# A change to a kernel

A Trainium2 kernel in raw Bass. Each change is traced through the code before it is run; then its result is given, and at the end why.

## The inputs

From the reference program:

~~~python
D_MODEL = 2048
BATCH = 1
SEQ = 256
DEPTH = 2
DEC_BATCH = 8
DEC_SEQ = 4
PAST_LEN = 1024
PAGE_SIZE = 128
D_MIX = 2 * D_MODEL
SSD_WIDTH = D_MIX // 2
SSD_HEAD_DIM = 64
SSD_HEADS = SSD_WIDTH // SSD_HEAD_DIM
SSD_GROUPS = 4
SSD_STATE = 128
SSD_CONV = 4
SSD_CHUNK = 128
SSD_CONV_CH = SSD_WIDTH + 2 * SSD_GROUPS * SSD_STATE
ATT_WIDTH = D_MIX // 4
HEAD_DIM = 64
N_Q_HEADS = ATT_WIDTH // HEAD_DIM
N_KV_HEADS = 4
Q_PER_KV = N_Q_HEADS // N_KV_HEADS
WINDOW = 128
ATT_BLOCK = 128
ROPE_THETA = 10000.0
W_BUF = min(WINDOW, PAST_LEN)
SC_WIDTH = D_MIX // 4
SC_CONV = 3
PLE_DIM = 256
EPS = 1e-6
IN_SIZES = (SSD_WIDTH, SSD_CONV_CH, SSD_HEADS,
            ATT_WIDTH, N_KV_HEADS * HEAD_DIM, N_KV_HEADS * HEAD_DIM, ATT_WIDTH,
            SC_WIDTH, SC_WIDTH, SC_WIDTH, SC_WIDTH)
N_IN = sum(IN_SIZES)
kernel_name = "hybrid_ssd_swa_shortconv_step"
_drawn_inputs = setup_inputs
def setup_inputs(seed: int = 0) -> dict:
    key = jax.random.key(seed)
    ks = jax.random.split(key, 24)
    f32 = jnp.float32
    nrm = lambda k, shape, scale: jax.random.normal(k, shape, f32) * scale
    dt0 = jnp.exp(jax.random.uniform(ks[16], (DEPTH, SSD_HEADS), f32, math.log(1e-3), math.log(1e-1)))
    return {
        "x_prompt": nrm(ks[0], (BATCH, SEQ, D_MODEL), 1.0),
        "x_sample": nrm(ks[1], (DEC_BATCH, DEC_SEQ, D_MODEL), 1.0),
        "p_prompt": nrm(ks[2], (DEPTH, BATCH, SEQ, PLE_DIM), 1.0),
        "p_sample": nrm(ks[3], (DEPTH, DEC_BATCH, DEC_SEQ, PLE_DIM), 1.0),
        "state_ssd_conv": nrm(ks[4], (DEPTH, DEC_BATCH, SSD_CONV - 1, SSD_CONV_CH), 1.0),
        "state_ssm": nrm(ks[5], (DEPTH, DEC_BATCH, SSD_HEADS, SSD_HEAD_DIM, SSD_STATE), 0.1),
        "cache_k": nrm(ks[6], (DEPTH, DEC_BATCH, W_BUF, N_KV_HEADS, HEAD_DIM), 1.0),
        "cache_v": nrm(ks[7], (DEPTH, DEC_BATCH, W_BUF, N_KV_HEADS, HEAD_DIM), 1.0),
        "state_sc_conv": nrm(ks[8], (DEPTH, DEC_BATCH, SC_CONV - 1, SC_WIDTH), 1.0),
        "w_in": nrm(ks[9], (DEPTH, D_MODEL, N_IN), D_MODEL ** -0.5),
        "w_out": nrm(ks[10], (DEPTH, D_MIX, D_MODEL), D_MIX ** -0.5),
        "norm_pre": 1.0 + nrm(ks[11], (DEPTH, D_MODEL), 0.02),
        "norm_post": 1.0 + nrm(ks[12], (DEPTH, D_MODEL), 0.02),
        "ssd_conv_w": nrm(ks[13], (DEPTH, SSD_CONV, SSD_CONV_CH), SSD_CONV ** -0.5),
        "ssd_conv_b": nrm(ks[14], (DEPTH, SSD_CONV_CH), 0.02),
        "ssd_a_log": jnp.log(jax.random.uniform(ks[15], (DEPTH, SSD_HEADS), f32, 1.0, 16.0)),
        "ssd_dt_bias": dt0 + jnp.log(-jnp.expm1(-dt0)),
        "ssd_d": 1.0 + nrm(ks[17], (DEPTH, SSD_HEADS), 0.02),
        "ssd_norm": 1.0 + nrm(ks[18], (DEPTH, SSD_WIDTH), 0.02),
        "attn_sinks": nrm(ks[19], (DEPTH, N_Q_HEADS), 0.5),
        "sc_conv_w": nrm(ks[20], (DEPTH, SC_CONV, SC_WIDTH), SC_CONV ** -0.5),
        "ple_proj": nrm(ks[21], (DEPTH, PLE_DIM, D_MODEL), PLE_DIM ** -0.5),
        "ple_gate": nrm(ks[22], (DEPTH, D_MODEL, D_MODEL), D_MODEL ** -0.5),
    }
def setup_inputs(seed=0):
    import zlib
    import numpy as np
    out = dict(_drawn_inputs(seed))
    spreads = {}
    factors = {'norm_post': 3.053, 'ssd_d': 4.681, 'ssd_norm': 2.895, 'attn_sinks': 25.593}
    for name, (base, spread) in spreads.items():
        noise = np.random.default_rng([zlib.crc32(name.encode()), seed]).standard_normal(out[name].shape)
        drawn = base * np.exp(spread * noise) if base else spread * noise
        out[name] = __import__('jax').numpy.asarray(drawn.astype(out[name].dtype))
    for name, factor in factors.items():
        out[name] = (out[name] * factor).astype(out[name].dtype)
    return out
~~~

## The kernel

This version passes the check below. Parts that the changes do not touch are left out, as marked.

~~~python
from contextlib import ExitStack
import concourse.bass as bass
from concourse import mybir
F32 = mybir.dt.float32
F32R = mybir.dt.float32r
ALU = mybir.AluOpType
ACT = mybir.ActivationFunctionType
AX = mybir.AxisListType
P = 128
DEPTH = 2
DM = 2048
KT = DM // P
# ... lines 13 to 15 left out
T = NPR + NSM
G = 4
HG = 8
HD = 64
NST = 128
GW = HG * HD
EPS = 1e-6
BLK = P
UNIT = KT * BLK
HALF = UNIT // 2
RING = 6
DTW = KT * 32 + 96
NEW_STATES = {19: ((0, "T1", 5), (1, "A0", 8)), 20: ((2, "A1", 7), (3, "T0", 6))}
LATE_STATES = {0: ((4, "A0", 9), (5, "A1", 8)), 1: ((6, "T0", 7), (7, "T1", 7))}
PRE_U = 4
GRP_U = 22
OUT_U0 = PRE_U + G * GRP_U
OUT_U = 2 * KT
# ... lines 34 to 44 stand in the diff
C_TRI = C_ID + P
C_ONE = C_TRI + T
C_SEQ = C_ONE + P
C_SEL = C_SEQ + NB
C_EPS = C_SEL + 32
NCONST = C_EPS + 2
# ... lines 51 to 57 left out
CW = FW - 3
SW_IN = 2 + NPR + NB * (2 + NS)
SW = SW_IN - 2
def hybrid_step(nc, wts, wdt, x0, p_t, npre, npost, gpar, dtpar, s0_t, kc_t, vc_t, cs_in, sc_in, consts, masks, resets,
                xs, kout, vout, kold, vold, conv_out, scv_out, ssm_p, ssm_s):
    ctx = ExitStack()
    with ctx:
        def sem(name):
            return ctx.enter_context(nc.semaphore(name))
        def sb(name, cols, dt=F32):
            return ctx.enter_context(nc.sbuf_tensor(name, [P, cols], dt))
        raw_names = ExitStack()
        RAW = [raw_names.enter_context(nc.sbuf_tensor(f"raw{i}", [P, HALF], F32)) for i in range(RING)]
# ... lines 71 to 73 left out
        HHI = sb("h_hi", KT * T, F32R)
        HLO = sb("h_lo", KT * T, F32R)
        YX = sb("y_or_x", 2 * KT * T)
        CST = sb("cst", NCONST)
# ... lines 78 to 84 left out
        TH = [sb(f"tanh{i}", CW) for i in range(2)]
# ... lines 86 to 91 left out
        RA = sb("rs_a", T)
# ... lines 93 to 96 left out
        ONE = sb("ln_warm", 1)
# ... lines 98 to 101 left out
        WK_N = 15360
# ... lines 103 to 105 left out
        def cut(n, restart=None):
# ... lines 107 to 121 left out
        HEAVY = at[0]
# ... lines 123 to 132 left out
        LATE = at[0]
# ... lines 134 to 151 left out
        DT0 = cut(T, HEAVY + 2400)
# ... lines 153 to 160 left out
        assert at[0] <= LATE
        KTT = cut(2 * T, LATE).rearrange("p (t n) -> p t n", n=T)
        KSW = cut(2 * T).rearrange("p (t n) -> p t n", n=T)
        VTT = cut(2 * T).rearrange("p (t n) -> p t n", n=T)
        VT = cut(2 * 3 * P).rearrange("p (t n) -> p t n", t=2)
        post = ctx.enter_context(ExitStack())
# ... lines 167 to 176 stand in the diff
        TRI = CST[:, C_TRI:C_TRI + T]
        TGV = TG[:, :].rearrange("p (c v h) -> p c v h", c=3, v=3)
        MAIN = [ctx.enter_context(nc.psum_tensor(f"main{i}", [P, 512], F32)) for i in range(2)]
        class Bank:
            def __init__(self, name, pre, grp, post_):
                self.t = ctx.enter_context(nc.psum_tensor(name, [P, 512], F32))
                self.full, self.free = sem(name + "_full"), sem(name + "_free")
                self.pre, self.grp, self.per = pre, grp, pre + G * grp + post_
            def in_pre(self, L, n):
                return L * self.per + (n + 1)
            def in_grp(self, L, g, n):
# ... lines 188 to 198 stand in the diff
        bank_free = [sem(f"main_free{i}") for i in range(2)]
        const_in, layer_in, dtw_in, xres_in, p_in = (sem(n) for n in ("const_in", "layer_in", "dtw_in", "xres_in", "p_in"))
        x_first = [sem(f"x_first{j}") for j in range(4)]
        x_most, x_final, x_stored, x_slab0 = (sem(n) for n in ("x_most", "x_final", "x_stored", "x_slab0"))
        x_out, x_sq, x_added = sem("x_out"), sem("x_sq"), sem("x_added")
# ... lines 204 to 217 left out
        th_ready, th_used = sem("th_ready"), sem("th_used")
# ... lines 219 to 237 left out
        def wait_alone(eng, name, s, v):
            eng.wait_ge(s, v)
            eng.sem_inc(passed[name], 1)
        def unit(L, k):
# ... lines 242 to 251 stand in the diff
        def it(L, g, per=1, n=0):
            return L * (G * per) + g * per + (n + 1)
        def smp(ap, w=NS):
# ... lines 255 to 260 left out
        block = ctx.enter_context(nc.Block())
        @block.sync
        def _(sp):
            def load_unit(u):
# ... lines 265 to 272 stand in the diff
                             wdt[L].rearrange("p (k c) -> p k c", c=P)[:, 0:n, 0:32]).then_inc(dtw_in, 16)
                sp.dma_start(DTRAW[:, n * 32:DTW], wdt[L][:, n * P:KT * P]).then_inc(dtw_in, 16)
            for j in range(4):
                c0 = j * 4 * T
                sp.dma_start(YX[:, c0:c0 + 4 * T], x0[:, c0:c0 + 4 * T]).then_inc(x_first[j], 16)
            sp.dma_start(CST[:, :], consts).then_inc(const_in, 16)
            for L in range(0, DEPTH):
# ... lines 280 to 283 left out
                sp.wait_ge(x_final, L + 1)
                sp.dma_start(NRM[:, 0:KT], npre[L]).then_inc(layer_in, 16)
                sp.dma_start(NRM[:, KT:2 * KT], npost[L]).then_inc(layer_in, 16)
                sp.dma_start(DTP[0:32, 0:2], dtpar[L]).then_inc(layer_in, 16)
                sp.dma_start(RST[0:32, :], resets).then_inc(layer_in, 16)
                load_unit(unit(L, 3))
                for g in range(0, G):
                    for k in range(GRP_U):
                        load_unit(gunit(L, g, k))
                        if k == (1 if g else 2):
                            if L + g > 0:
                                sp.wait_ge(y_sq, it(L, g - 1, 3, 2))
                            sp.wait_ge(s1_stored, L * (G * 16) + g * 16 + 16)
                            sp.wait_ge(k_stored, L * 32 + 32)
                            sp.wait_ge(tok_ready, L + 1)
                            for r in range(2):
                                sp.dma_start(KCUR[64 * r:64 * r + 64, :], kout[L, g]).then_inc(att_in, 16)
                            sp.dma_start(KC[0:64, :], kc_t[L, g]).then_inc(att_in, 16)
                            sp.dma_start(MSK, masks).then_inc(msk_in, 16)
                        if k == 3:
                            sp.wait_ge(v_stored, L * 128 + 128)
                            sp.dma_start(VC, vc_t[L, g].rearrange("w (b d) -> w b d", d=HD)).then_inc(val_in, 16)
                            v_g = vout[L, g]
                            sp.dma_start(VCUR[:, 0:2, :], v_g[0:NPR].rearrange("(c p) d -> p c d", p=P)).then_inc(val_in, 16)
                            sp.dma_start(VCUR[0:NSM, 2, :], v_g[NPR:T]).then_inc(val_in, 16)
                        if k == 4:
                            sp.wait_ge(ssd_done, it(L, g))
                            sp.wait_ge(conv_saved, L * (G * 6) + g * 6 + 2)
                            sp.dma_start(GP[:, :], gpar[L, g]).then_inc(gp_in, 16)
                            sp.dma_start(CSI[:, :], cs_in[L, g]).then_inc(sin_in, 16)
                            sp.dma_start(SCI[:, :], sc_in[L, g]).then_inc(sin_in, 16)
                        if 15 <= k < 19:
                            i = k - 15
                            if i == 0:
                                sp.wait_ge(att_done, it(L, g))
# ... lines 319 to 322 left out
                for m in range(1, KT // 2):
                    for k in range(4):
                        load_unit(L * LAYER_U + m * 4 + (OUT_U0 + k))
                        if m == 3 and k == 1 and L + 1 < DEPTH:
                            sp.wait_ge(state_stored, L * (G * 16) + (G * 16 + 16))
                            load_dt(L + 1)
                        if m == 1 and k == 1:
                            sp.wait_ge(y_lo, L * 16 + 16)
                            sp.wait_ge(x_slab0, 16)
                            sp.wait_ge(x_stored, L * 32 + 32)
                            sp.dma_start(PRAW, p_t[L]).then_inc(p_in, 16)
                            sp.dma_start(YX[:, 0:2 * T], xs[L][:, 0:2 * T]).then_inc(xres_in, 16)
                    sp.dma_start(YX[:, bass.ds(m * (2 * T), 2 * T)], xs[L][:, bass.ds(m * (2 * T), 2 * T)]).then_inc(xres_in, 16)
                for k in range(2):
                    load_unit(unit(L, PLE_U0 + k))
                for m in range(0, KT // 2):
                    for k in range(2):
                        load_unit(L * LAYER_U + m * 2 + (GATE_U0 + k))
        @block.tensor
        def _(pe):
# ... lines 343 to 349 stand in the diff
                mm(out, w_hi, x_lo_, start=False, stop=False)
# ... lines 351 to 357 stand in the diff
                    wait_half(u, k)
                    last = product(MAIN[b][:, 0:T], u, k, HHI, HLO, k, k == 0, k == KT - 1)
                    if k % 8 == 7:
                        last.then_inc(halves_used, 1)
            for b in bank_free:
                pe.sem_inc(b, 1)
            for bk in SIDE:
                pe.sem_inc(bk.free, 1)
            wait(const_in, 16)
            for L in range(0, DEPTH):
                wait(xsq_sum, L + 1)
                wait(T0.free, T0.in_pre(L, 0))
                mm(T0.t[:, 0:T], ONES, SQ[:, :], start=True, stop=True).then_inc(T0.full, 1)
# ... lines 371 to 386 stand in the diff
                    mm(T1.t[:, 0:T], w, HLO[:, c0:c0 + T], start=False, stop=False)
# ... lines 388 to 394 stand in the diff
                    wait(bk.free, bk.in_pre(L, 0))
                    for c in range(3):
                        n = P if c < 2 else NSM
                        last = tr(bk.t[0:n, c * P:c * P + P], VTT[:, i, c * P:c * P + n], ID)
                    last.then_inc(bk.full, 1)
                def turn_steps():
                    wait(dt_ready, L + 1)
                    wait_alone(pe, "pe", T0.free, T0.in_pre(L, 1))
                    for v, a in enumerate((DT0, AC0, W0)):
                        for c in range(3):
                            n = P if c < 2 else NSM
                            last = tr(T0.t[0:n, c * 96 + v * 32:c * 96 + v * 32 + 32], a[0:32, c * P:c * P + n], ID[0:32, 0:32])
                    last.then_inc(T0.full, 1)
                def new_state(g, b, bk, n):
                    wait(bk.free, bk.in_grp(L, g, n))
# ... lines 410 to 413 left out
                for g in range(0, G):
                    def use(bk, n):
                        wait(bk.free, bk.in_grp(L, g, n))
# ... lines 417 to 439 left out
                    def decay(h):
                        bk, n = ((A0, 4), (A1, 3))[h % 2]
                        use(bk, n + h // 2)
                        mm(bk.t[:, 0:T], SEL[0:96, h:h + 1].to_broadcast([96, P]), AC3[0:96, :], start=True, stop=True).then_inc(bk.full, 1)
                    def y_pair(i):
                        use(YB, 3 + i)
                        wait(mh_ready, it(L, g, HG, 2 * i + 1))
                        for c in range(3):
                            w = P if c < 2 else NSM
                            for r in range(2):
                                h = 2 * i + r
                                m = MH[h % 6]
                                last = mm(YB.t[64 * r:64 * r + 64, c * P:c * P + w], XDT[0:w, c, h * HD:(h + 1) * HD],
                                          m[0:w, c * P:c * P + w], start=True, stop=True)
                        last.then_inc(YB.full, 1)
                        use(YO, 3 + i)
                        cc = XC[:, 1, :]
                        mm(YO.t[:, 0:P], S0[:, i * P:(i + 1) * P], cc[:, P:2 * P], start=True, stop=True)
                        for b in range(NB):
                            last = mm(YO.t[:, P + NS * b:P + NS * b + NS], S0T[:, b * GW + i * P:b * GW + (i + 1) * P],
# ... lines 460 to 466 stand in the diff
                            turn_steps()
                            turn_values(0)
                            turn_values(1)
# ... lines 470 to 477 left out
                        if k == 4:
                            wait(qsm_ready, it(L, g))
                            for s, bk, n in ((0, YB, 0), (1, YO, 0), (2, A0, 1)):
# ... lines 481 to 495 left out
                        if k == 9:
                            wait_alone(pe, "pe", T0.free, T0.in_grp(L, g, 2))
                            tr(T0.t[0:NSM, 0:P], PS[:, NB * P:NB * P + NSM], ID).then_inc(T0.full, 1)
# ... lines 499 to 502 left out
                        if k == 10:
# ... lines 504 to 523 left out
                            last.then_inc(YO.full, 1)
# ... lines 525 to 533 left out
                        if k == 15:
# ... lines 535 to 537 left out
                            mm(T1.t[:, :], BT[:, 0, :], XW[:, 0, :], start=True, stop=True).then_inc(T1.full, 1)
# ... lines 539 to 550 left out
                        if k == 17:
                            use(T0, 5)
                            mm(T0.t[:, :], BT[:, 1, :], XW[:, 1, :], start=True, stop=True).then_inc(T0.full, 1)
# ... lines 554 to 559 left out
                        if k == 21:
                            wait(y_sq, it(L, g, 3, 2))
                            use(T1, 6)
                            mm(T1.t[:, 0:T], ONES, SQ[:, :], start=True, stop=True).then_inc(T1.full, 1)
                def out_pair(u, part):
                    hi, lo = ((HHI, HLO), (YHI, YLO))[part]
                    for k in range(KT):
                        if k % 2 == 0:
                            wait(y_lo, L * KT + ((part * KT + k) // 2 + 1))
# ... lines 569 to 578 stand in the diff
                        wait_half(u, k)
                        last = product(MAIN[b][:, 0:T], u, k, HHI, HLO, k, k == 0, False)
                        if k % 8 == 7:
                            last.then_inc(halves_used, 1)
                    for k in range(KT):
                        wait_half(u + 1, k)
# ... lines 585 to 614 stand in the diff
                        product(e, u, 2 * m, HHI, HLO, KT - 2, True, False)
                        product(e, u, 2 * m + 1, HHI, HLO, KT - 1, False, True).then_inc(filled, 1)
# ... lines 617 to 637 stand in the diff
            def split_hi(h):
                if h >= NHALF:
                    return
                if h >= RING:
                    act.wait_ge(halves_used, h - RING + 1)
                act.wait_ge(*slot_landed(h))
                fn(WHI[h % RING][:, :], RAW[h % RING][:, :], ACT.Copy).then_inc(hi_done, 1)
            def split_after(u):
                split_hi(2 * u + 5)
                split_hi(2 * u + 6)
            def swap(dst, src):
# ... lines 649 to 656 stand in the diff
                fn(RS[:, :], RV[:, :], ACT.Exp, scale=-0.5).then_inc(norm_ln, 1)
            for j in range(4):
                act.wait_ge(x_first[j], 16)
                fn(XSQ[:, j * 4 * T:(j + 1) * 4 * T], YX[:, j * 4 * T:(j + 1) * 4 * T], ACT.Square).then_inc(xsq_done, 1)
            act.wait_ge(const_in, 16)
            act.sem_inc(state_stored, 16)
            act.sem_inc(s1_stored, 16)
            act.sem_inc(csout_stored, 16)
            act.sem_inc(scout_stored, 16)
            for L in range(0, DEPTH):
                rsqrt(T0, T0.in_pre(L, 0), 1.0 / DM, C_EPS)
                for i in range(KT):
                    if L == 0 and i in (2, 4, 6, 8, 10):
                        split_hi(i // 2 - 1)
                    if L == 0 and i == 2:
                        act.wait_ge(dtw_in, 32)
                        fn(YHI[:, 0:DTW], DTRAW[:, :], ACT.Copy).then_inc(dt_hi, 1)
                    act.wait_ge(h_scaled, L * KT + (i + 1))
                    fn(HHI[:, i * T:(i + 1) * T], HF[i % 6], ACT.Copy).then_inc(h_hi, 1)
                act.wait_ge(layer_in, L * 64 + 64)
                fn(DTP[0:32, 2:3], DTP[0:32, 1:2], ACT.Exp)
                for k in range(PRE_U):
                    act.wait_ge(halves_used, used(unit(L, k)))
                    if k < 2:
                        swap(KSW[:, k, :], MAIN[k % 2]).then_inc(k_swapped, 1)
                    else:
                        fn(VTT[:, k - 2, :], MAIN[k % 2][:, 0:T], ACT.Copy).then_inc(v_ready, 1)
                        act.drain().then_inc(bank_free[k % 2], 1)
                    split_after(unit(L, k))
                    if k == 0:
                        act.wait_ge(dt_abs, L + 1)
                        fn(DTE[0:32, :], DTU[0:32, :], ACT.Exp, scale=-1.0).then_inc(dt_exp, 1)
                        act.wait_ge(dt_u, L + 1)
                        fn(DTC[0:32, :], DTU[0:32, :], ACT.Ln).then_inc(dt_ln, 1)
                    if k == 1:
# ... lines 692 to 697 left out
                        fn(W0[0:32, :], DTE[0:32, :], ACT.Exp, scale=-1.0).then_inc(dt_wexp, 1)
# ... lines 699 to 725 left out
                for g in range(0, G):
# ... lines 727 to 745 left out
                    for k in range(GRP_U):
# ... lines 747 to 839 left out
                        if k == 15:
                            act.wait_ge(T1.full, T1.in_grp(L, g, 4))
                            fn(S0, T1.t[:, :], ACT.Copy).then_inc(s0_ready, 1)
                            act.drain().then_inc(T1.free, 1)
# ... lines 844 to 865 left out
                act.wait_ge(halves_used, 2 * unit(L, OUT_U0))
                act.wait_ge(sc_done, L * (G * 2) + (G * 2 + 1))
                for j in range(KT):
                    if j == 4:
                        group_norm(G - 1)
                    if j == 12:
                        split_hi(2 * unit(L, OUT_U0) + 6)
                    if j == 8:
                        split_hi(2 * unit(L, OUT_U0) + 5)
# ... lines 875 to 877 left out
                    fn((HHI if j < 8 else YHI)[:, c:c + 2 * T], YX[:, y:y + 2 * T], ACT.Copy).then_inc(y_hi, 1)
                split_hi(2 * unit(L, OUT_U0) + 7)
                split_hi(2 * unit(L, OUT_U0) + 8)
                split_hi(2 * unit(L, OUT_U0) + 9)
                split_hi(2 * unit(L, OUT_U0) + 10)
                def keep_mix(mp, m):
                    i = 2 * mp + m
                    act.wait_ge(mix_added, L * KT + mp * 2 + (m + 1))
# ... lines 886 to 899 stand in the diff
                            fn(HHI[:, (KT - 2) * T:KT * T], PRAW, ACT.Copy).then_inc(p_hi, 1)
                act.wait_ge(halves_used, used(unit(L, OUT_U0 + 3)))
                keep_mix(0, 0)
                keep_mix(0, 1)
                split_after(unit(L, OUT_U0 + 3))
                store_states(G - 1)
# ... lines 906 to 920 stand in the diff
                            act.wait_ge(p_lo, L + 1)
# ... lines 922 to 932 stand in the diff
                        act.wait_ge(x_mid, L * (KT // 2) + ((m - lag) // 2 + 1))
                        fn(HHI[:, c0:c0 + 2 * T], YX[:, c0:c0 + 2 * T], ACT.Copy).then_inc(x_hi, 1)
                def square(m, tile):
# ... lines 936 to 948 stand in the diff
                c0 = (KT - 2) * T
# ... lines 950 to 958 stand in the diff
                act.dma_start(xs[L + 1][:, c0:KT * T], YX[:, c0:KT * T]).then_inc(x_stored, 16)
            act.wait_ge(x_stored, DEPTH * 32 + 32)
# ... lines 961 to 968 left out
        def _(dve):
            tt, ts, stt = nc.vector.tensor_tensor, nc.vector.tensor_scalar, nc.vector.scalar_tensor_tensor
            def lo(dst, raw, hi):
                return tt(dst, raw, hi.bitcast(F32), ALU.subtract)
            def split_lo(h):
                if h >= NHALF:
                    return
                dve.wait_ge(hi_done, h + 1)
                lo(WLO[h % RING][:, :], RAW[h % RING][:, :], WHI[h % RING][:, :]).then_inc(lo_done, 1)
            def split_after(u):
                split_lo(2 * u + 4)
                split_lo(2 * u + 5)
            def rsqrt(bank, n, inv, eps, meanwhile=None):
                dve.wait_ge(norm_read, n)
                ts(RA[:, :], bank.t[:, 0:T], -0.5 * inv, -0.5 * eps, ALU.mult, ALU.add)
                if meanwhile is not None:
                    split_lo(meanwhile)
                dve.wait_ge(norm_ln, n)
                tt(RV[:, :], RS[:, :], RS[:, :], ALU.mult).then_inc(bank.free, 1)
                dve.drain()
                tt(RV[:, :], RV[:, :], RA[:, :], ALU.mult)
                dve.drain()
                stt(RS[:, :], RV[:, :], 1.5, RS[:, :], ALU.add, ALU.mult)
                dve.drain()
            def rotate(dst, swapped, main, b):
                tt(dst, main[:, 0:T], COS, ALU.mult).then_inc(bank_free[b], 1)
# ... lines 995 to 997 left out
            dve.sem_inc(th_used, 2)
            dve.sem_inc(mix_added, 2)
            dve.sem_inc(x_added, 2)
            dve.sem_inc(ssd_done, 1)
            dve.sem_inc(sc_done, 1)
# ... lines 1003 to 1016 left out
            for L in range(0, DEPTH):
# ... lines 1018 to 1091 left out
                for g in range(0, G):
# ... lines 1093 to 1133 left out
                    for k in range(GRP_U):
# ... lines 1135 to 1273 left out
                        if k == 18:
                            dve.wait_ge(T0.full, T0.in_grp(L, g, 5))
# ... lines 1276 to 1279 left out
                            tt(S1, T0.t[:, :], S1, ALU.add).then_inc(T0.free, 1)
                            dve.drain().then_inc(s1_ready, 1)
                        if 18 <= k < 21:
                            dve.wait_ge(sq_ready, it(L, g, 4, k - 17))
                            tt(SQ[:, :], SQ[:, :], RV[:, :], ALU.add).then_inc(y_sq, 1)
# ... lines 1285 to 1288 left out
                for j in range(KT):
# ... lines 1290 to 1295 left out
                    if j == 12:
                        split_lo(2 * unit(L, OUT_U0) + 6)
                    c, y = y_pair_at(j)
                    hi, rest = (HHI, HLO) if j < 8 else (YHI, YLO)
                    dve.wait_ge(y_hi, L * KT + (j + 1))
                    lo(rest[:, c:c + 2 * T], YX[:, y:y + 2 * T], hi[:, c:c + 2 * T]).then_inc(y_lo, 1)
                split_lo(2 * unit(L, OUT_U0) + 7)
                split_lo(2 * unit(L, OUT_U0) + 8)
                late_states(G - 1, 0)
                late_states(G - 1, 1)
                split_lo(2 * unit(L, OUT_U0) + 9)
                nc.vector.memset(SQ[:, :], 0.0)
                dve.drain()
                def add_mix_square(i):
                    dve.wait_ge(mix_sq, L * KT + i + 1)
                    tt(SQ[:, :], SQ[:, :], MSQ[i % 2][:, :], ALU.add).then_inc(mix_added, 1)
                    dve.drain()
                split_after(unit(L, OUT_U0 + 3))
                add_mix_square(0)
                add_mix_square(1)
                for mp in range(1, KT // 2):
# ... lines 1317 to 1330 stand in the diff
                    dve.wait_ge(x_hi, L * (KT // 2) + (j + 1))
                    c0, c1 = 2 * j * T, 2 * (j + 1) * T
                    lo(HLO[:, c0:c1], YX[:, c0:c1], HHI[:, c0:c1]).then_inc(x_lo, 1)
                for j in range(KT // 2):
                    c0 = 2 * j * T
                    mix = MIX[:, c0:c0 + 2 * T].rearrange("p (a n) -> p a n", a=2)
                    tt(mix, mix, RS[:, :].unsqueeze(1).to_broadcast([P, 2, T]), ALU.mult)
# ... lines 1338 to 1378 stand in the diff
                    dve.drain()
                add_square(KT - 1)
                dve.drain().then_inc(xsq_sum, 1)
        @block.gpsimd
        def _(pool):
            tt = nc.gpsimd.tensor_tensor
            pool.sem_inc(conv_saved, 2)
            pool.sem_inc(sc_saved, 1)
            pool.sem_inc(x_stored, 32)
            pool.wait_ge(xsq_done, 4)
            pool.wait_ge(raw_landed[3], 16)
            pool.dma_start(xs[0], YX[:, 0:KT * T]).then_inc(x_slab0, 16)
            pool.wait_ge(const_in, 16)
            for L in range(0, DEPTH):
                for g in range(0, G):
                    for k in range(GRP_U):
# ... lines 1395 to 1402 left out
                        if k == 13:
                            pool.wait_ge(b3_ready, it(L, g))
                            w = 3 * NSM
                            tt(BM3[0:w, :, :], B3[0:w, :].bitcast(F32).unsqueeze(1).to_broadcast([w, NB, P]),
                               CST[0:w, C_SEQ:C_SEQ + NB].unsqueeze(2).to_broadcast([w, NB, P]), ALU.mult).then_inc(bm_ready, 1)
# ... lines 1408 to 1420 left out
def shape_constants():
# ... lines 1422 to 1424 left out
    inv = np.exp(f(-np.log(10000.0)) * np.arange(half, dtype=f) * f(2.0 / HD))
# ... lines 1426 to 1454 left out
def kernel(**inputs):
# ... lines 1456 to 1459 left out
    D = DEPTH
    z0, xbc0 = 0, 2048
    x_0, b_0, c_0 = xbc0, xbc0 + 2048, xbc0 + 2048 + 512
# ... lines 1463 to 1475 left out
    wts = np.empty((D, LAYER_U, P, KT, P), np.float32)
# ... lines 1477 to 1543 left out
    sp = o["ssm_p"].reshape(D, G, NST, HG, HD).transpose(0, 1, 3, 4, 2).reshape(D, 1, 32, HD, NST)
# ... lines 1545 to 1548 left out
~~~

## The check

Each version is built for the chip and then run in the instruction-level simulator with its race detector on. The run must end, and the outputs must be finite and agree with the reference within bounds. A version can fail by a data race, a semaphore race, a deadlock, NaN or inf, wrong values, a read of memory that it has not written, or a refusal by the build. The simulator fills memory that was never written with NaN and refuses most reads of bytes that still belong to an earlier tile.

## Change 1, to the kernel above

~~~diff
--- before.py
+++ after.py
@@ -34,11 +34,22 @@
 PLE_U0 = OUT_U0 + OUT_U
 GATE_U0 = PLE_U0 + 2
 LAYER_U = GATE_U0 + KT
-LAYER_F = OUT_U0 + 2 * KT + KT // 2
-E_BANKS = 4
-def wts_unit(n):
+E_BANKS = 7
+SIDE_BY_SIDE = {0: 2, OUT_U0: 2, OUT_U0 + 2: 2, GATE_U0: 3}
+def run_of(n):
+    u = n % LAYER_U
+    for first, width in SIDE_BY_SIDE.items():
+        if first <= u < first + width:
+            return n - u + first, width
+    return n, 1
+def half_at(n, c):
+    first, width = run_of(n)
+    return 2 * first + c * width + (n - first)
+def half_source(h):
+    first, width = run_of(h // 2)
+    n, c = first + (h - 2 * first) % width, (h - 2 * first) // width
     u = n % LAYER_U - OUT_U0
-    return n + (1 if u == 1 else -1 if u == 2 else 0)
+    return n + (1 if u == 1 else -1 if u == 2 else 0), c
 NUNITS = DEPTH * LAYER_U
 C_COS, C_SIN = 0, T
 C_ID = 2 * T
@@ -167,10 +178,8 @@
         YHI = post.enter_context(nc.sbuf_tensor("yssd_hi", [P, KT * T], F32R))
         YLO = post.enter_context(nc.sbuf_tensor("yssd_lo", [P, KT * T], F32R))
         MIX = post.enter_context(nc.sbuf_tensor("mix", [P, KT * T], F32))
-        assert LATE >= 2 * KT * T + 7 * T
-        post_pad = post.enter_context(nc.sbuf_tensor("post_pad", [P, 2 * T], F32))
         DTRAW = post.enter_context(nc.sbuf_tensor("dt_raw", [P, DTW], F32))
-        assert 3 * KT * T + 2 * T + DTW <= WK_N and 2 * KT * T + UNIT - KT * T <= HEAVY + 2400
+        assert 3 * KT * T + DTW <= WK_N and LATE >= 2 * KT * T + 7 * T and 2 * KT * T + UNIT - KT * T <= HEAVY + 2400
         PRAW = YX[:, KT * T:KT * T + 2 * T]
         COS, SIN = CST[:, C_COS:C_COS + T], CST[:, C_SIN:C_SIN + T]
         ID, ONES = CST[:, C_ID:C_ID + P], CST[:, C_ONE:C_ONE + P]
@@ -188,11 +197,12 @@
                 return L * self.per + g * self.grp + (self.pre + n + 1)
             def in_post(self, L, n):
                 return L * self.per + (self.pre + G * self.grp + n + 1)
-        A0, A1 = Bank("a0", 0, 10, KT // 4), Bank("a1", 0, 9, KT // 4)
-        YB, YO = Bank("yb", 1, 7, 0), Bank("yo", 1, 7, 0)
-        T0, T1 = Bank("t0", 2, 8, 1), Bank("t1", 1, 8, 0)
+        A0, A1 = Bank("a0", 0, 10, 3), Bank("a1", 0, 9, 2)
+        YB, YO = Bank("yb", 1, 7, 2), Bank("yo", 1, 7, 2)
+        T0, T1 = Bank("t0", 2, 8, 1), Bank("t1", 1, 8, 2)
         BANKS = {"A0": A0, "A1": A1, "T0": T0, "T1": T1}
         SIDE = [A0, A1, YB, YO, T0, T1]
+        E_SIDE = [A0, A1, YB, YO, T1]
         raw_landed = [sem(f"raw_landed{i}") for i in range(RING)]
         hi_done, lo_done = sem("hi_done"), sem("lo_done")
         halves_used, e_filled = sem("halves_used"), sem("e_filled")
@@ -242,10 +252,14 @@
             return L * LAYER_U + k
         def gunit(L, g, k):
             return L * LAYER_U + g * GRP_U + (PRE_U + k)
-        def fill_bank(L, g, k):
-            return L * (LAYER_F // 2) + g * (GRP_U // 2) + (PRE_U // 2 + k // 2 + 1)
+        OUT_F = PRE_U // 2 + G * GRP_U // 2
+        E_F = OUT_F + KT // 2
+        GATE_F = E_F + 3
+        def fill(L, b, n):
+            return L * (GATE_F + KT // 2 - b) + n + 1
         def used(u):
-            return 2 * u + 2
+            first, width = run_of(u)
+            return 2 * (first + width)
         def slot_landed(h):
             return raw_landed[h % RING], 16 * (h // RING + 1)
         NHALF = 2 * NUNITS
@@ -265,8 +279,8 @@
                 for h in (2 * u, 2 * u + 1):
                     if h >= RING:
                         sp.wait_ge(halves_used, h - RING + 1)
-                    c = h % 2 * HALF
-                    sp.dma_start(RAW[h % RING][:, :], wts[wts_unit(u)][:, c:c + HALF]).then_inc(raw_landed[h % RING], 16)
+                    n, c = half_source(h)
+                    sp.dma_start(RAW[h % RING][:, :], wts[n][:, c * HALF:(c + 1) * HALF]).then_inc(raw_landed[h % RING], 16)
             def load_dt(L):
                 n = KT - 1
                 sp.dma_start(DTRAW[:, 0:n * 32].rearrange("p (k c) -> p k c", c=32),
@@ -343,7 +357,7 @@
             mm, tr = nc.tensor.matmul, nc.tensor.transpose
             wait = pe.wait_ge
             def product(out, u, n, hi, lo, k, start, stop):
-                s, c = (2 * u + n // 8) % RING, n % 8 * BLK
+                s, c = half_at(u, n // 8) % RING, n % 8 * BLK
                 w_hi, w_lo = WHI[s][:, c:c + BLK], WLO[s][:, c:c + BLK]
                 x_hi_, x_lo_ = hi[:, k * T:(k + 1) * T], lo[:, k * T:(k + 1) * T]
                 mm(out, w_hi, x_hi_, start=start, stop=False)
@@ -351,7 +365,7 @@
                 return mm(out, w_lo, x_hi_, start=False, stop=stop)
             def wait_half(u, n):
                 if n % 8 == 0:
-                    wait(lo_done, 2 * u + n // 8 + 1)
+                    wait(lo_done, half_at(u, n // 8) + 1)
             def project(u, b, fb):
                 wait(bank_free[b], fb)
                 for k in range(KT):
@@ -371,16 +385,14 @@
                 wait(dt_lo, L + 1)
                 wait(T1.free, T1.in_pre(L, 0))
                 for b in range(2):
-                    wait(bank_free[b], L * (LAYER_F // 2) + 1)
+                    wait(bank_free[b], fill(L, b, 0))
                 for n in range(KT):
                     wait(h_lo, L * KT + (n + 1))
                     for k in range(2):
                         wait_half(unit(L, k), n)
                         last = product(MAIN[k][:, 0:T], unit(L, k), n, HHI, HLO, n, n == 0, n == KT - 1)
-                        if k == 0 and n % 8 == 7:
+                        if n % 8 == 7:
                             last.then_inc(halves_used, 1)
-                        if k == 1 and n == KT - 1:
-                            last.then_inc(halves_used, 2)
                     w, wl = YHI[:, n * 32:n * 32 + P], YLO[:, n * 32:n * 32 + P]
                     c0 = n * T
                     mm(T1.t[:, 0:T], w, HHI[:, c0:c0 + T], start=(n == 0), stop=False)
@@ -388,7 +400,7 @@
                     last = mm(T1.t[:, 0:T], wl, HHI[:, c0:c0 + T], start=False, stop=(n == KT - 1))
                 last.then_inc(T1.full, 1)
                 for k in (2, 3):
-                    project(unit(L, k), k % 2, L * (LAYER_F // 2) + (k // 2 + 1))
+                    project(unit(L, k), k % 2, fill(L, k % 2, k // 2))
                 def turn_values(i):
                     bk = (YB, YO)[i]
                     wait(v_ready, L * 2 + (i + 1))
@@ -460,7 +472,7 @@
                                       cc[:, NPR + NS * b:NPR + NS * b + NS], start=True, stop=True)
                         last.then_inc(YO.full, 1)
                     for k in range(GRP_U):
-                        project(gunit(L, g, k), k % 2, fill_bank(L, g, k))
+                        project(gunit(L, g, k), k % 2, fill(L, k % 2, (PRE_U + g * GRP_U + k) // 2))
                         if k < 2 and g > 0:
                             late_states(g - 1, k)
                         if g == 0 and k == 0:
@@ -569,10 +581,8 @@
                         for m in range(2):
                             wait_half(u + m, k)
                             last = product(MAIN[m][:, 0:T], u + m, k, hi, lo, k, part == 0 and k == 0, part == 1 and k == KT - 1)
-                            if m == 0 and k % 8 == 7:
+                            if k % 8 == 7:
                                 last.then_inc(halves_used, 1)
-                            if m == 1 and k == KT - 1:
-                                last.then_inc(halves_used, 2)
                 def out_tile(u, b, fb):
                     wait(bank_free[b], fb)
                     for k in range(KT):
@@ -585,30 +595,29 @@
                         last = product(MAIN[b][:, 0:T], u + 1, k, YHI, YLO, k, False, k == KT - 1)
                         if k % 8 == 7:
                             last.then_inc(halves_used, 1)
-                fb0 = LAYER_F // 2
                 for m in range(2):
-                    wait(bank_free[m], L * fb0 + (OUT_U0 // 2 + 1))
+                    wait(bank_free[m], fill(L, m, OUT_F))
                 out_pair(unit(L, OUT_U0), 0)
                 late_states(G - 1, 0)
                 late_states(G - 1, 1)
                 out_pair(unit(L, OUT_U0 + 2), 1)
                 for mp in range(1, KT // 2):
                     for m in range(2):
-                        out_tile(L * LAYER_U + mp * 4 + (OUT_U0 + 2 * m), m, L * fb0 + mp + (OUT_U0 // 2 + 1))
+                        out_tile(L * LAYER_U + mp * 4 + (OUT_U0 + 2 * m), m, fill(L, m, OUT_F + mp))
                 wait(p_lo, L + 1)
                 for s in range(2):
                     u = unit(L, PLE_U0 + s)
                     for m in range(8):
                         wait_half(u, 2 * m)
-                        q, n = m % E_BANKS, 2 * s + m // E_BANKS
+                        n, q = divmod(8 * s + m, E_BANKS)
                         if q < 2:
-                            wait(bank_free[q], L * fb0 + ((OUT_U0 + KT) // 2 + n + 1))
+                            wait(bank_free[q], fill(L, q, E_F + n))
                             e, filled = MAIN[q][:, 0:T], e_filled
                         else:
-                            bk = (A0, A1)[q - 2]
+                            bk = E_SIDE[q - 2]
                             wait(bk.free, bk.in_post(L, n))
                             e, filled = bk.t[:, 0:T], bk.full
-                        if s == 0 and m == 4:
+                        if s == 0 and m == 2:
                             wait(mix_added, L * KT + (KT + 2))
                             wait(T0.free, T0.in_post(L, 0))
                             mm(T0.t[:, 0:T], ONES, SQ[:, :], start=True, stop=True).then_inc(T0.full, 1)
@@ -617,21 +626,22 @@
                         if m % 4 == 3:
                             pe.drain().then_inc(halves_used, 1)
                 for m in range(2):
-                    wait(bank_free[m], L * fb0 + ((OUT_U0 + KT + KT // 2) // 2 + 1))
+                    wait(bank_free[m], fill(L, m, GATE_F))
+                wait(A0.free, A0.in_post(L, 2))
+                first = (MAIN[0], MAIN[1], A0.t)
                 for k in range(KT):
                     if k % 2 == 0:
                         wait(x_lo, L * (KT // 2) + (k // 2 + 1))
-                    for m in range(2):
+                    for m in range(3):
                         u = unit(L, GATE_U0 + m)
                         wait_half(u, k)
-                        last = product(MAIN[m][:, 0:T], u, k, HHI, HLO, k, k == 0, k == KT - 1)
-                        if m == 0 and k % 8 == 7:
+                        last = product(first[m][:, 0:T], u, k, HHI, HLO, k, k == 0, k == KT - 1)
+                        if k % 8 == 7:
                             last.then_inc(halves_used, 1)
-                        if m == 1 and k == KT - 1:
-                            last.then_inc(halves_used, 2)
-                for mp in range(1, KT // 2):
-                    for m in range(2):
-                        project(L * LAYER_U + mp * 2 + (GATE_U0 + m), m, L * fb0 + mp + ((OUT_U0 + KT + KT // 2) // 2 + 1))
+                pe.sem_inc(A0.full, 1)
+                for i in range(3, KT):
+                    b = (i + 1) % 2
+                    project(unit(L, GATE_U0 + i), b, fill(L, b, GATE_F + (i - 1) // 2))
         @block.scalar
         def _(act):
             fn = nc.scalar.activation
@@ -649,8 +659,9 @@
                 for a, b in ((0, 32), (32, 0), (64, 96), (96, 64)):
                     last = fn(dst[a:a + 32, :], src[b:b + 32, 0:T], ACT.Copy)
                 return last
-            def rsqrt(bank, ready, inv, eps_col):
-                fn(ONE[:, :], CST[:, C_ONE:C_ONE + 1], ACT.Ln)
+            def rsqrt(bank, ready, inv, eps_col, warm=True):
+                if warm:
+                    fn(ONE[:, :], CST[:, C_ONE:C_ONE + 1], ACT.Ln)
                 act.wait_ge(bank.full, ready)
                 fn(RV[:, :], bank.t[:, 0:T], ACT.Ln, scale=inv, bias=CST[:, eps_col:eps_col + 1]).then_inc(norm_read, 1)
                 act.drain()
@@ -886,14 +897,19 @@
                     if i == 7:
                         act.wait_ge(state_stored, L * (G * 16) + (G * 16 + 16))
                     fn(MSQ[m][:, :], MAIN[m][:, 0:T], ACT.Square).then_inc(mix_sq, 1)
+                    if i == KT - 1:
+                        fn(ONE[:, :], CST[:, C_ONE:C_ONE + 1], ACT.Ln)
                     fn(MIX[:, i * T:(i + 1) * T], MAIN[m][:, 0:T], ACT.Copy, scale=NRM[:, KT + i:KT + i + 1]).then_inc(bank_free[m], 1)
                 def mix_pair(mp, last=False):
                     for q in range(4):
+                        if last and q == 3:
+                            split_hi(2 * unit(L, OUT_U0 + 2 * KT - 1) + 5)
                         if q % 2:
                             m = q // 2
                             act.wait_ge(halves_used, used(L * LAYER_U + mp * 4 + OUT_U0 + 2 * m + 1))
                             keep_mix(mp, m)
-                        split_after(L * LAYER_U + mp * 4 + (OUT_U0 + q))
+                        if not last or q < 3:
+                            split_after(L * LAYER_U + mp * 4 + (OUT_U0 + q))
                         if last and q == 2:
                             act.wait_ge(p_in, L * 16 + 16)
                             act.wait_ge(halves_used, used(unit(L, OUT_U0 + 2 * KT - 2)))
@@ -906,15 +922,12 @@
                 for mp in range(1, KT // 2 - 1):
                     mix_pair(mp)
                 mix_pair(KT // 2 - 1, True)
-                lag = 8
+                lag = 4
+                rsqrt(T0, T0.in_post(L, 0), 1.0 / DM, C_EPS, False)
+                first_half = 2 * unit(L, GATE_U0)
                 for m in range(KT + lag):
-                    if m == 4:
-                        rsqrt(T0, T0.in_post(L, 0), 1.0 / DM, C_EPS)
-                        split_hi(2 * unit(L, PLE_U0) + 5)
-                    if m == 8:
-                        split_hi(2 * unit(L, PLE_U0) + 6)
-                    if m == KT + 1:
-                        split_after(unit(L, PLE_U0 + 1))
+                    if m in (3, 6, 9, 12, 15):
+                        split_hi(first_half + m // 3 - 1)
                     if m < KT:
                         c0 = (KT + m) * T
                         if m == 0:
@@ -922,11 +935,11 @@
                         q = m % E_BANKS
                         if q < 2:
                             bank, free = MAIN[q], bank_free[q]
-                            act.wait_ge(e_filled, L * (KT // 2) + (m // 4 * 2 + q + 1))
+                            act.wait_ge(e_filled, L * 6 + (m // E_BANKS * 2 + q + 1))
                         else:
-                            bk = (A0, A1)[q - 2]
+                            bk = E_SIDE[q - 2]
                             bank, free = bk.t, bk.free
-                            act.wait_ge(bk.full, bk.in_post(L, m // 4))
+                            act.wait_ge(bk.full, bk.in_post(L, m // E_BANKS))
                         fn(YX[:, c0:c0 + T], bank[:, 0:T], ACT.Copy, scale=0.5).then_inc(free, 1)
                     if m >= lag and m % 2 == 0:
                         c0 = (m - lag) * T
@@ -936,13 +949,20 @@
                     act.wait_ge(x_out, L * KT + tile + 1)
                     act.wait_ge(x_added, L * KT + tile + 1)
                     fn(MSQ[m][:, :], YX[:, bass.ds(tile * T, T)], ACT.Square).then_inc(x_sq, 1)
-                for mp in range(0, KT // 2 - 1):
-                    for m in range(2):
-                        act.wait_ge(halves_used, used(L * LAYER_U + mp * 2 + GATE_U0 + m))
-                        act.wait_ge(th_used, L * 72 + mp * 2 + (56 + m + 1))
-                        fn(TH[m][:, 0:T], MAIN[m][:, 0:T], ACT.Tanh, scale=0.5).then_inc(th_ready, 1)
-                        split_after(L * LAYER_U + mp * 2 + (GATE_U0 + m))
-                        square(m, mp * 2 + m)
+                def gate_tanh(i):
+                    bank = MAIN[i] if i < 2 else A0.t if i == 2 else MAIN[(i + 1) % 2]
+                    act.wait_ge(halves_used, used(unit(L, GATE_U0 + i)))
+                    act.wait_ge(th_used, L * 72 + (56 + i + 1))
+                    fn(TH[i % 2][:, 0:T], bank[:, 0:T], ACT.Tanh, scale=0.5).then_inc(th_ready, 1)
+                for h in range(5, 9):
+                    split_hi(first_half + h)
+                for i in range(KT - 2):
+                    gate_tanh(i)
+                    if i < 2:
+                        split_hi(first_half + 9 + i)
+                    if i > 2:
+                        split_after(unit(L, GATE_U0 + i))
+                    square(i % 2, i)
                 if L + 1 < DEPTH:
                     act.wait_ge(dtw_in, L * 32 + 64)
                     fn(YHI[:, 0:DTW], DTRAW[:, :], ACT.Copy).then_inc(dt_hi, 1)
@@ -950,9 +970,7 @@
                 act.wait_ge(x_most, L + 1)
                 act.dma_start(xs[L + 1][:, 0:c0], YX[:, 0:c0]).then_inc(x_stored, 16)
                 for m in range(2):
-                    act.wait_ge(halves_used, used(unit(L, GATE_U0 + KT - 2 + m)))
-                    act.wait_ge(th_used, L * 72 + (70 + m + 1))
-                    fn(TH[m][:, 0:T], MAIN[m][:, 0:T], ACT.Tanh, scale=0.5).then_inc(th_ready, 1)
+                    gate_tanh(KT - 2 + m)
                     split_after(unit(L, GATE_U0 + KT - 2 + m))
                     square(m, KT - 2 + m)
                 act.wait_ge(x_final, L + 2)
@@ -1317,14 +1335,17 @@
                     for q in range(4):
                         last_tile = mp == KT // 2 - 1 and q == 3
                         if last_tile:
+                            split_lo(2 * unit(L, OUT_U0 + 4 * mp + q) + 4)
                             add_mix_square(KT - 1)
-                        split_after(unit(L, OUT_U0 + 4 * mp + q))
+                            split_lo(2 * unit(L, OUT_U0 + 4 * mp + q) + 5)
+                        else:
+                            split_after(unit(L, OUT_U0 + 4 * mp + q))
                         if q % 2 and not last_tile:
                             add_mix_square(2 * mp + q // 2)
                         if mp == KT // 2 - 1 and q == 2:
                             dve.wait_ge(p_hi, L + 1)
                             lo(HLO[:, (KT - 2) * T:KT * T], PRAW, HHI[:, (KT - 2) * T:KT * T]).then_inc(p_lo, 1)
-                split_lo(2 * unit(L, PLE_U0) + 4)
+                first_half = 2 * unit(L, GATE_U0)
                 rsqrt(T0, L * 6 + 6, 1.0 / DM, EPS)
                 dve.wait_ge(xres_in, L * (KT * 8) + KT * 8)
                 def mid_lo(j):
@@ -1338,41 +1359,43 @@
                     dve.drain()
                     x = YX[:, c0:c0 + 2 * T]
                     tt(x, x, MIX[:, c0:c0 + 2 * T], ALU.add).then_inc(x_mid, 1)
-                    if j in (1, 3, 5):
-                        split_lo(2 * unit(L, PLE_U0) + j // 2 + 5)
+                    if j < 3:
+                        split_lo(first_half + j)
                     if j > 0:
                         mid_lo(j - 1)
+                    if 4 <= j < 7:
+                        split_lo(first_half + j - 1)
                 mid_lo(KT // 2 - 1)
                 nc.vector.memset(SQ[:, :], 0.0)
                 dve.drain()
-                def add_gated(mp, m):
-                    dve.wait_ge(th_ready, L * 72 + mp * 2 + (56 + m + 1))
-                    stt(RA[:, :], TH[m][:, 0:T], 1.0, YX[:, bass.ds((mp * 2 + KT + m) * T, T)], ALU.add, ALU.mult).then_inc(th_used, 1)
-                    dve.drain().then_inc(bank_free[m], 1)
-                    x = YX[:, bass.ds((mp * 2 + m) * T, T)]
+                def add_gated(i):
+                    e, x = YX[:, (KT + i) * T:(KT + i + 1) * T], YX[:, i * T:(i + 1) * T]
+                    free = bank_free[i] if i < 2 else A0.free if i == 2 else bank_free[(i + 1) % 2]
+                    dve.wait_ge(th_ready, L * 72 + (56 + i + 1))
+                    stt(RA[:, :], TH[i % 2][:, 0:T], 1.0, e, ALU.add, ALU.mult).then_inc(th_used, 1)
+                    dve.drain().then_inc(free, 1)
                     tt(x, x, RA[:, :], ALU.add).then_inc(x_out, 1)
-                    dve.drain()
+                    return dve.drain()
                 def add_square(tile):
                     dve.wait_ge(x_sq, L * KT + tile + 1)
                     tt(SQ[:, :], SQ[:, :], MSQ[tile % 2][:, :], ALU.add).then_inc(x_added, 1)
-                for mp in range(0, KT // 2 - 1):
-                    for m in range(2):
-                        split_after(unit(L, GATE_U0 + 2 * mp + m))
-                        add_gated(mp, m)
-                        if 2 * mp + m > 0:
-                            add_square(2 * mp + m - 1)
+                for h in range(6, 9):
+                    split_lo(first_half + h)
+                for i in range(KT - 2):
+                    if i > 2:
+                        split_after(unit(L, GATE_U0 + i))
+                    add_gated(i)
+                    if i < 1:
+                        split_lo(first_half + 9 + i)
+                    if i > 0:
+                        add_square(i - 1)
                 dve.drain().then_inc(x_most, 1)
                 if L + 1 < DEPTH:
                     dve.wait_ge(dt_hi, L + 2)
                     lo(YLO[:, 0:DTW], DTRAW[:, :], YHI[:, 0:DTW]).then_inc(dt_lo, 1)
                 for m in range(2):
                     split_after(unit(L, GATE_U0 + KT - 2 + m))
-                    dve.wait_ge(th_ready, L * 72 + (70 + m + 1))
-                    e0, x_0 = (2 * KT - 2 + m) * T, (KT - 2 + m) * T
-                    stt(RA[:, :], TH[m][:, 0:T], 1.0, YX[:, e0:e0 + T], ALU.add, ALU.mult).then_inc(th_used, 1)
-                    dve.drain().then_inc(bank_free[m], 1)
-                    tt(YX[:, x_0:x_0 + T], YX[:, x_0:x_0 + T], RA[:, :], ALU.add).then_inc(x_out, 1)
-                    last = dve.drain()
+                    last = add_gated(KT - 2 + m)
                     if m == 1:
                         last.then_inc(x_final, 1)
                     add_square(KT - 3 + m)
~~~

### Trace

1. Hunks in the diff's order.
- Constants: `E_BANKS` goes 4 to 7; `SIDE_BY_SIDE`, `run_of`, `half_at` and `half_source` renumber weight halves.
- SBUF: `post_pad` goes, so `DTRAW` moves down 2*T columns; the asserts merge.
- Banks: post counts of A0, A1, YB, YO, T1 change; `E_SIDE` is new.
- `fill` replaces `fill_bank`; `used` follows runs; `load_unit` reads `half_source`.
- PE: pre, out pair and first gates release halves one at a time; embedding products go round seven banks; three gate tiles run together in MAIN0, MAIN1, A0, then `pe.sem_inc(A0.full, 1)`.
- ACT: `rsqrt` gets `warm`; the last tile's splits move; `lag` goes 8 to 4; splits sit at m = 3, 6, 9, 12, 15; `gate_tanh`.
- DVE: the last tile's splits, `split_lo` inside the j loop, and `add_gated` change.

2. Does the half numbering stay a permutation? For width 3 at first unit f, `half_at` gives 2f, 2f+1, 2f+2 for the three first halves and 2f+3 to 2f+5 for the second ones. `half_source` inverts that: h-2f = 4 gives unit f+1, c = 1. For the out runs the 1/2 unit swap is kept. Releases come in the same order, one at k=7 and one at k=15 for each m, so `used` = 2*(first+width) is exact. The six halves of the first three gates fit `RING = 6`. This closes on `return 2 * first + c * width + (n - first)`.

3. Do the `fill` totals agree with the uses? OUT_F = 2+44 = 46, E_F = 54, GATE_F = 57. MAIN0 takes embedding tiles 0, 7, 14 and MAIN1 takes 1, 8, 15, three each. Gates: MAIN0 takes i = 0, 3, 5, ..., 15, which is 8; MAIN1 takes 1, 4, ..., 14, which is 7. The layer totals are 65 and 64, matching `GATE_F + KT // 2 - b`. For i=15, (i-1)//2 = 7 is the eighth gate use. Exact.

4. Side banks: A0 holds tiles 2 and 9 plus gate 2, which is 3; A1 has 3 and 10; YB 4 and 11; YO 5 and 12; T1 6 and 13. These match the post counts 3, 2, 2, 2, 2. `e_filled` gets 3+3 = 6 a layer, matching `L * 6`. Gate 2's A0 is freed by DVE through `A0.free if i == 2`.

5. Can `pe.sem_inc(A0.full, 1)` satisfy an ACT wait early? The Trainium skill's PSUM page warns that a sequencer increment may precede matmul completion. The last earlier A0.full wait is `in_post(L, 1)` at ACT m=9. PE reaches the increment only after `wait(x_lo, ...)` for all eight pairs, and the last pair needs x_hi from ACT at m=18, later than m=9. No wait names the value of the third use, so the increment is harmless.

6. SBUF: T = 288, so YHI, YLO and MIX take 3*16*288 = 13824 columns, and DTW = 608 makes 14432 <= 15360. The lines that place LATE are left out, so the new overlap of `DTRAW` with earlier cuts cannot be settled in full.

7. Does each half get split once, in order? Let Q = 2*PLE_U0, so first_half F = Q+4. ACT in the last out pair: q=2 is unit PLE_U0-2 and splits Q+1 and Q+2; q=3 splits only 2*(PLE_U0-1)+5 = Q+3. Then the m loop gives F+0 at m=3, F+1 at m=6, F+2 at m=9, F+3 at m=12, F+4 at m=15. After that loop come `for h in range(5, 9)` (F+5 to F+8), then F+9 and F+10, then i=3 gives F+11 and F+12. DVE: q=3 gives Q+2 and Q+3; j = 0, 1, 2 give F+0 to F+2; j = 4, 5, 6 give F+3 to F+5; then F+6 to F+8, F+9, and i=3 gives F+10 and F+11. Every half appears once on both engines. Coverage is right; the order across engines is still open.

8. Does the moved T0 norm stall? PE at s=0, m=2 waits `mix_added`; DVE adds tile 15's square after Q+2, needing only `mix_sq` from ACT's `keep_mix`. ACT's `split_hi` of Q+3 needs halves_used >= Q-2, met once unit PLE_U0-2 is consumed. ACT then waits T0.full before emptying any embedding bank, and PE has needed only MAIN0, MAIN1 and A0 by then. No cycle here.

9. The j loop against the m loop, layer 0. DVE per j: add x and raise `x_mid` to j+1; `if j < 3: split_lo(first_half + j)`; `mid_lo(j - 1)`, which waits x_hi >= j; `if 4 <= j < 7: split_lo(first_half + j - 1)`. ACT per m: optional split, bank copy for m < 16, and for even m >= 4 a wait on `x_mid` >= (m-4)//2+1 followed by x_hi.
- j=0: F+0 comes from ACT m=3, which needs no x_mid. Runs.
- j=1: F+1 comes from m=6's start, after m=4 needed x_mid 1. Runs.
- j=2: F+2 from m=9; m=8 needs x_mid 3, already raised by j=2. Runs.
- j=4: F+3 from m=12; m=10 needs x_mid 4. Runs.
- j=5: F+4 from m=15; m=14 needs x_mid 6, raised by j=5 itself. Runs.
- j=6: x_mid becomes 7; `mid_lo(5)` needs x_hi 6, from m=14; then `split_lo(F+5)` executes `dve.wait_ge(hi_done, h + 1)`, that is F+6.

10. Who raises hi_done to F+6? By step 7 ACT has split through F+4, so hi_done is F+5 while the m loop lasts. F+5 is split only after `for m in range(KT + lag)`, which runs m = 0 to 19. Could ACT leave the loop first? At m=16 it wants x_mid >= 7 and passes. At m=18 it wants (18-4)//2+1 = 8. The eighth increment is DVE's j=7, after j=6's blocked `split_lo`. ACT waits for DVE j=7; DVE waits at j=6 for ACT's split of F+5. Each engine issues its own stream in order, so neither gets past. `h >= NHALF` does not spare it, since F of layer 0 is far below 2*NUNITS.

11. Could ring space or another producer break the cycle? halves_used is irrelevant, because ACT never reaches that `split_hi`. The printed lines show no other `x_mid` or `hi_done` increment. The old loop put its splits at j = 1, 3, 5 with `lag = 8`, a different pairing.

12. Remaining places: `add_gated` uses TH[i % 2] with `th_used` waits two back, and the RA reuse has drains; nothing there is reached. Step 6's overlap is only possible, with its lines unseen. The cycle of steps 9 and 10 holds on every schedule in layer 0, so it ranks first. The forecast is that the run hangs with ACT on x_mid and DVE on hi_done.

Verdict before the run: it deadlocks (chance of passing: 3 in 100).

### Result

The version deadlocked.

~~~text
DeadlockException: Deadlock detected!
simulate(): machine quiescent with 43 timeline(s) still parked — deadlock:
  core 0 I-20116: parked on SemWait { wait: SyncWait { sync_type: semaphore, id: 229, ant_name: Some("x_mid"), wait_mode: sem_ge_imm, wait_value: Some(8), wait_reg: None }, receive_overhead_ns: 8 }
  core 0 I-24806: parked on SemWait { wait: SyncWait { sync_type: semaphore, id: 118, ant_name: Some("hi_done"), wait_mode: sem_ge_imm, wait_value: Some(258), wait_reg: None }, receive_overhead_ns: 7 }
  core 0 I-27466: parked on SemWait { wait: SyncWait { sync_type: semaphore, id: 218, ant_name: Some("u_ready"), wait_mode: sem_ge_imm, wait_value: Some(9), wait_reg: None }, receive_overhead_ns: 8 }
  core 0 I-683: parked on SemWait { wait: SyncWait { sync_type: semaphore, id: 120, ant_name: Some("halves_used"), wait_mode: sem_ge_imm, wait_value: Some(256), wait_reg: None }, receive_overhead_ns: 0 }
  core 0 I-8955: parked on SemWait { wait: SyncWait { sync_type: semaphore, id: 119, ant_name: Some("lo_done"), wait_mode: sem_ge_imm, wait_value: Some(258), wait_reg: None }, receive_overhead_ns: 29 }
[cut]
~~~

## Trying a fix

Steps 9 and 10 found it: ACT is parked on `x_mid` 8 (m=18), DVE on `hi_done` 258, half 257 = F+5 with F = 252. The repair must split F+5 on ACT before that wait; m=18's start leaves DVE's schedule alone. The message is cut.

~~~diff
--- before.py
+++ after.py
@@ -927,5 +927,5 @@
                 first_half = 2 * unit(L, GATE_U0)
                 for m in range(KT + lag):
-                    if m in (3, 6, 9, 12, 15):
+                    if m in (3, 6, 9, 12, 15, 18):
                         split_hi(first_half + m // 3 - 1)
                     if m < KT:
@@ -955,5 +955,5 @@
                     act.wait_ge(th_used, L * 72 + (56 + i + 1))
                     fn(TH[i % 2][:, 0:T], bank[:, 0:T], ACT.Tanh, scale=0.5).then_inc(th_ready, 1)
-                for h in range(5, 9):
+                for h in range(6, 9):
                     split_hi(first_half + h)
                 for i in range(KT - 2):
~~~

At m=18 `split_hi` takes F+5 before the `x_mid` wait. It needs `halves_used` F, which PE's last embedding drain supplies without any gate product. DVE then finishes j=6 and raises `x_mid` to 8. The later range starts at F+6, so no half repeats, and F+6 to F+8 need only the first gate halves. The gate counts agree on paper; the moved `DTRAW`, resting on left-out cuts, and races hidden by the deadlock remain the risks. Chance of passing: 79 in 100.

The patched version passed the check.

The pass confirms that splitting F+5 on ACT at m = 18 ends the deadlock and that no second fault shows; the patched version was not run on a chip. The patch cures the fault. It gives up only ACT's place for F+5 after the m loop. The try said that the repair must split F+5 on ACT before the `x_mid` wait, which is too strong: by the printed waits, ending DVE's `if 4 <= j < 7` at 6 and starting its later range at 5 would break the cycle too (not run). The `DTRAW` doubt was a guess at left-out lines.

## Why change 1 failed

The rule comes from the code: each engine issues its waits in program order, so two engines hang when each needed increment stands behind the other's wait. Before the change, DVE's last split in the j loop, at j = 5, took a half that ACT split at m = `KT + 1`, whose earlier trips needed `x_mid` no higher than 5. A chip would hang as well: the Trainium skill's page on debugging hangs lists an unsatisfiable set of semaphore waits as a cause (not run).

The trace in hindsight. The forecast was right. Step 10 decided it, with step 9 supplying the trips. Steps 9, 10 and 11 hold. Step 6 rested on left-out lines for where LATE falls. The patched version keeps that `DTRAW` placement, the `pe.sem_inc(A0.full, 1)` of step 5 and the half numbering of step 2, so its pass settles those doubts for the check, not for a chip.

To carry over. When a change moves interleaved work between two engines' loops, list for each trip the semaphore value that each wait needs, and confirm, up to the last trip, that the other engine can raise it without first passing a wait whose increment stands behind this one.
